# Start-up of the step kernel: splitting the first copies between ScalarE and VectorE, quartering the first weight piece, reordering the first projection, and filler matmuls on TensorE

A Trainium2 kernel in raw Bass, reviewed for correctness before it was run.

## The reference

~~~python
import jax, jax.numpy as jnp
from jax import lax
import numpy as np
D_MODEL = 1024
BATCH = 1
SEQ = 256
DEPTH = 2
DEC_BATCH = 8
DEC_SEQ = 1
PAST_LEN = 2048
PAGE_SIZE = 128
N_HEADS = 8
HEAD_K = D_MODEL // N_HEADS
HEAD_V = D_MODEL // N_HEADS
CHUNK = 32
CONV_W = 3
D_FF = 7 * D_MODEL // 2
N_EXPERTS = 8
TOP_K = 2
N_EVEN = (DEPTH + 1) // 2
N_ODD = DEPTH // 2
EPS = 1e-6
kernel_name = "hgrn2_shortconv_moe_hybrid_step"
F32 = jnp.float32
def rmsnorm(x, g):
    xf = x.astype(F32)
    y = xf * lax.rsqrt(jnp.mean(xf * xf, axis=-1, keepdims=True) + EPS) * g.astype(F32)
    return y.astype(x.dtype)
def hgrn2_features(xn, w_in, lb):
    bs, t, _ = xn.shape
    q, fl, v, gate = jnp.split(xn @ w_in, 4, axis=-1)
    q = jax.nn.silu(q.astype(F32)).reshape(bs, t, N_HEADS, HEAD_K)
    f = lb + (1.0 - lb) * jax.nn.sigmoid(fl.astype(F32))
    logf = jnp.log(f).reshape(bs, t, N_HEADS, HEAD_K)
    k = (1.0 - f).reshape(bs, t, N_HEADS, HEAD_K)
    v = v.astype(F32).reshape(bs, t, N_HEADS, HEAD_V)
    return q, k, v, logf, gate
def hgrn2_chunked(q, k, v, logf):
    bs, t = q.shape[:2]
    n = t // CHUNK
    def to_chunks(a):
        return a.reshape(bs, n, CHUNK, N_HEADS, a.shape[-1]).swapaxes(0, 1)
    G = jnp.cumsum(to_chunks(logf), axis=2)
    mask = jnp.tril(jnp.ones((CHUNK, CHUNK), dtype=bool))
    def step(S, xs):
        qc, kc, vc, Gc = xs
        g_last = Gc[:, -1]
        q_in = qc * jnp.exp(Gc)
        k_in = kc * jnp.exp(-Gc)
        A = jnp.where(mask, jnp.einsum('bthk,bshk->bhts', q_in, k_in), 0.0)
        o = jnp.einsum('bhts,bshv->bthv', A, vc) + jnp.einsum('bthk,bhkv->bthv', q_in, S)
        k_dec = kc * jnp.exp(g_last[:, None] - Gc)
        S = jnp.exp(g_last)[..., None] * S + jnp.einsum('bshk,bshv->bhkv', k_dec, vc)
        return S, o
    S0 = jnp.zeros((bs, N_HEADS, HEAD_K, HEAD_V), F32)
    S, o = lax.scan(step, S0, (to_chunks(q), to_chunks(k), to_chunks(v), G))
    o = o.swapaxes(0, 1).reshape(bs, t, N_HEADS, HEAD_V)
    return o, S
def hgrn2_recurrent(q, k, v, logf, S0):
    def step(S, xs):
        qt, kt, vt, lft = xs
        S = jnp.exp(lft)[..., None] * S + kt[..., None] * vt[..., None, :]
        return S, jnp.einsum('bhk,bhkv->bhv', qt, S)
    S, o = lax.scan(step, S0.astype(F32), tuple(a.swapaxes(0, 1) for a in (q, k, v, logf)))
    return o.swapaxes(0, 1), S
def hgrn2_out(o, gate, g_norm, w_out, dtype):
    bs, t = o.shape[:2]
    o = o * lax.rsqrt(jnp.mean(o * o, axis=-1, keepdims=True) + EPS)
    o = o.reshape(bs, t, D_MODEL) * g_norm.astype(F32) * jax.nn.silu(gate.astype(F32))
    return o.astype(dtype) @ w_out
def short_conv_mix(xn, buf, w_in, conv_w, w_out):
    b, c, h = jnp.split(xn @ w_in, 3, axis=-1)
    u = c * h
    u_ext = jnp.concatenate([buf.astype(u.dtype), u], axis=1)
    t = u.shape[1]
    y = conv_w[0] * u_ext[:, 0:t]
    for j in range(1, CONV_W):
        y = y + conv_w[j] * u_ext[:, j:j + t]
    return (b * y) @ w_out, u_ext[:, -(CONV_W - 1):]
def swiglu(x, w1, w3, w2):
    return (jax.nn.silu(x @ w1) * (x @ w3)) @ w2
def moe_swiglu(x, router, w1, w3, w2):
    bs, t, d = x.shape
    xt = x.reshape(-1, d)
    logits = (xt @ router).astype(F32)
    top_v, top_i = lax.top_k(logits, TOP_K)
    gates = jax.nn.softmax(top_v, axis=-1)
    combine = jnp.sum(jax.nn.one_hot(top_i, N_EXPERTS, dtype=F32) * gates[..., None], axis=1)
    out = jnp.zeros(xt.shape, F32)
    for e in range(N_EXPERTS):
        out = out + combine[:, e:e + 1] * swiglu(xt, w1[e], w3[e], w2[e]).astype(F32)
    return out.astype(x.dtype).reshape(bs, t, d)
def setup_inputs(seed: int = 0) -> dict:
    key = jax.random.key(seed)
    ks = jax.random.split(key, 20)
    n = lambda k, s, sc: jax.random.normal(k, s, F32) * sc
    D = D_MODEL
    return {
        "x_prompt": n(ks[0], (BATCH, SEQ, D), 1.0),
        "x_sample": n(ks[1], (DEC_BATCH, DEC_SEQ, D), 1.0),
        "state_hgrn": n(ks[2], (DEC_BATCH, N_EVEN, N_HEADS, HEAD_K, HEAD_V), 0.5),
        "state_conv": n(ks[3], (DEC_BATCH, N_ODD, CONV_W - 1, D), 1.0),
        "norm_mix": 1.0 + n(ks[4], (DEPTH, D), 0.02),
        "norm_ffn": 1.0 + n(ks[5], (DEPTH, D), 0.02),
        "norm_final": 1.0 + n(ks[6], (D,), 0.02),
        "hgrn_w_in": n(ks[7], (N_EVEN, D, 4 * D), D ** -0.5),
        "hgrn_lb": n(ks[8], (DEPTH + 1, D), 0.1),
        "hgrn_g_norm": 1.0 + n(ks[9], (N_EVEN, D), 0.02),
        "hgrn_w_out": n(ks[10], (N_EVEN, D, D), D ** -0.5),
        "conv_w_in": n(ks[11], (N_ODD, D, 3 * D), D ** -0.5),
        "conv_w": n(ks[12], (N_ODD, CONV_W, D), CONV_W ** -0.5),
        "conv_w_out": n(ks[13], (N_ODD, D, D), D ** -0.5),
        "ffn_w1": n(ks[14], (N_EVEN, D, D_FF), D ** -0.5),
        "ffn_w3": n(ks[15], (N_EVEN, D, D_FF), D ** -0.5),
        "ffn_w2": n(ks[16], (N_EVEN, D_FF, D), D_FF ** -0.5),
        "moe_router": n(ks[17], (N_ODD, D, N_EXPERTS), D ** -0.5),
        "moe_w1": n(ks[18], (N_ODD, N_EXPERTS, D, D_FF), D ** -0.5),
        "moe_w3": n(jax.random.fold_in(ks[19], 0), (N_ODD, N_EXPERTS, D, D_FF), D ** -0.5),
        "moe_w2": n(jax.random.fold_in(ks[19], 1), (N_ODD, N_EXPERTS, D_FF, D), D_FF ** -0.5),
    }
def reference(x_prompt, x_sample, state_hgrn, state_conv, norm_mix, norm_ffn, norm_final,
              hgrn_w_in, hgrn_lb, hgrn_g_norm, hgrn_w_out, conv_w_in, conv_w, conv_w_out,
              ffn_w1, ffn_w3, ffn_w2, moe_router, moe_w1, moe_w3, moe_w2):
    lb_all = jnp.cumsum(jax.nn.softmax(hgrn_lb.astype(F32), axis=0), axis=0)
    xp, xs = x_prompt, x_sample
    hgrn_p, hgrn_s, conv_p, conv_s = [], [], [], []
    for i in range(DEPTH):
        j = i // 2
        if i % 2 == 0:
            xn = rmsnorm(xp, norm_mix[i])
            q, k, v, lf, gate = hgrn2_features(xn, hgrn_w_in[j], lb_all[i])
            o, S = hgrn2_chunked(q, k, v, lf)
            xp = xp + hgrn2_out(o, gate, hgrn_g_norm[j], hgrn_w_out[j], xp.dtype)
            hgrn_p.append(S.astype(xp.dtype))
            xn = rmsnorm(xs, norm_mix[i])
            q, k, v, lf, gate = hgrn2_features(xn, hgrn_w_in[j], lb_all[i])
            o, S = hgrn2_recurrent(q, k, v, lf, state_hgrn[:, j])
            xs = xs + hgrn2_out(o, gate, hgrn_g_norm[j], hgrn_w_out[j], xs.dtype)
            hgrn_s.append(S.astype(state_hgrn.dtype))
            xp = xp + swiglu(rmsnorm(xp, norm_ffn[i]), ffn_w1[j], ffn_w3[j], ffn_w2[j])
            xs = xs + swiglu(rmsnorm(xs, norm_ffn[i]), ffn_w1[j], ffn_w3[j], ffn_w2[j])
        else:
            zero_buf = jnp.zeros((xp.shape[0], CONV_W - 1, D_MODEL), xp.dtype)
            y, buf = short_conv_mix(rmsnorm(xp, norm_mix[i]), zero_buf, conv_w_in[j], conv_w[j], conv_w_out[j])
            xp = xp + y
            conv_p.append(buf)
            y, buf = short_conv_mix(rmsnorm(xs, norm_mix[i]), state_conv[:, j], conv_w_in[j], conv_w[j], conv_w_out[j])
            xs = xs + y
            conv_s.append(buf.astype(state_conv.dtype))
            xp = xp + moe_swiglu(rmsnorm(xp, norm_ffn[i]), moe_router[j], moe_w1[j], moe_w3[j], moe_w2[j])
            xs = xs + moe_swiglu(rmsnorm(xs, norm_ffn[i]), moe_router[j], moe_w1[j], moe_w3[j], moe_w2[j])
    y_prompt = rmsnorm(xp, norm_final)
    y_sample = rmsnorm(xs, norm_final)
    state_hgrn_prompt = jnp.stack(hgrn_p, axis=1)
    state_hgrn_sample = jnp.stack(hgrn_s, axis=1)
    state_conv_prompt = jnp.stack(conv_p, axis=1)
    state_conv_sample = jnp.stack(conv_s, axis=1)
    return (y_prompt, y_sample, state_hgrn_prompt, state_hgrn_sample, state_conv_prompt, state_conv_sample)
_drawn_inputs = setup_inputs
def setup_inputs(seed=0):
    import zlib
    import numpy as np
    out = dict(_drawn_inputs(seed))
    spreads = {}
    factors = {}
    for name, (base, spread) in spreads.items():
        noise = np.random.default_rng([zlib.crc32(name.encode()), seed]).standard_normal(out[name].shape)
        drawn = base * np.exp(spread * noise) if base else spread * noise
        out[name] = __import__('jax').numpy.asarray(drawn.astype(out[name].dtype))
    for name, factor in factors.items():
        out[name] = (out[name] * factor).astype(out[name].dtype)
    return out
~~~

## The kernel before

This version passed the check below.

Parts that the change does not touch are left out, as marked.

~~~python
from contextlib import ExitStack
import concourse.bass as bass
from concourse import mybir
ALU = mybir.AluOpType
ACT = mybir.ActivationFunctionType
AX = mybir.AxisListType
F32 = mybir.dt.float32
F32R = mybir.dt.float32r
BF16 = mybir.dt.bfloat16
I32 = mybir.dt.int32
P = 128
EPS = 1e-6
RAW = 3
SPLIT = 3
AHEAD = SPLIT - 1
SPLIT_M = 6
AHEAD_M = SPLIT_M - 1
def build(nc, x_prompt, x_sample, state_hgrn, state_conv, norm_mix, norm_ffn, norm_final,
          hgrn_w_in, hgrn_lb, hgrn_g_norm, hgrn_w_out, conv_w_in, conv_w, conv_w_out,
          ffn_w1, ffn_w3, ffn_w2, moe_router, moe_w1, moe_w3, moe_w2,
          y_prompt, y_sample, hgrn_prompt, hgrn_sample, conv_prompt, conv_sample):
    D = x_prompt.shape[2]
    TP = x_prompt.shape[1]
    B = x_sample.shape[0]
    T = TP + B
    DT = D // P
    BLK = TP // P
    TT = BLK + 1
    CH = 32
    CPB = P // CH
    NC = TP // CH
    FF = ffn_w1.shape[2]
    FW = 512
    FB = FF // FW
    E = moe_router.shape[2]
    CW = 4096
    PW = CW // 2
    rows = [P] * BLK + [B]
    C_IN, C_OUT = 0, 8
    C_FFN = C_OUT + 2
    C_CIN = C_FFN + 3 * FB
    C_COUT = C_CIN + 6
    C_MOE = C_COUT + 2
    JOB = 3 * FB
    SLOTS = 3 * P
    IN_ORDER = [2, 0, 4, 3, 1, 5, 6, 7]
    NORMS = ["mix0", "ffn0", "mix1"]
    CIN_ORDER = [2, 3, 4, 5, 0, 1]
# ... lines 49 to 51 left out
    with ExitStack() as ctx:
        top = [(nc.sbuf_base + 63) // 64 * 64]
        def at(name, shape, dt, offset):
            return nc.alloc_sbuf_tensor_at(name, shape, dt, offset=offset)
        def size(shape, dt):
# ... lines 57 to 81 left out
        VN = {"mix0": 0, "mix1": 8, "ffn0": 16, "ffn1": 24, "final": 32, "lb0": 40, "lb1": 48,
              "lb2": 56, "gn": 64, "cw0": 72, "cw1": 80, "cw2": 88}
        NV = 96
# ... lines 85 to 90 left out
        BR = 3 * 32
# ... lines 92 to 113 left out
        HALF = size([P, 4, T], F32)
        SLOT_OF, NTH_IN = (0, 1, 0, 1, 2, 3, 0, 1), (1, 1, 2, 2, 1, 1, 3, 3)
# ... lines 116 to 137 left out
        UE = 2 + TP + 3 * B
# ... lines 139 to 152 left out
        NS = 3 * E
# ... lines 154 to 165 left out
        xg_rows = nc.dram_tensor("xg_rows", (E * SLOTS, D), F32).ap()
        y_rows = nc.dram_tensor("y_rows", (E * SLOTS, D), F32).ap()
        FILL = E * SLOTS // (FB - 1)
# ... lines 169 to 173 left out
        Q = [ctx.enter_context(nc.psum_tensor(f"Q{i}", [P, 4, 512], F32)) for i in range(2)]
        sems = {}
        def sem(name):
            if name not in sems:
                sems[name] = ctx.enter_context(nc.semaphore(name))
# ... lines 179 to 192 left out
        QA, QB = Q[place["up0"][0]], Q[place["up1"][0]]
# ... lines 194 to 200 left out
        def quad_free(name):
            return sem(f"quad_free{place[name][0]}")
        def before_quad(eng, name):
            _, nth = place[name]
            if nth:
                eng.wait_ge(quad_free(name), 2 * nth)
        def let_go(name):
            return quad_free(name)
        raw_loaded = [[sem(f"raw_loaded{i}_{half}") for half in range(2)] for i in range(RAW)]
        hi_done, lo_done, used = sem("hi_done"), sem("lo_done"), sem("pieces_used")
        OBANK = (0, 1, 3)
# ... lines 212 to 247 left out
        def _(sp):
            def chunk(n, src, slot=None):
# ... lines 250 to 253 left out
                for half in range(2):
                    if not isinstance(n, int) or n >= RAW:
                        sp.wait_ge(lo_done, n * 2 - (2 * RAW - 1 - half))
                    ks = slice(k // 2 * half, k // 2 * (half + 1))
                    sp.dma_start(dst[:, ks, :], src[:, ks, :]).then_inc(raw_loaded[slot][half], 16)
            sp.dma_start(xrows[:, 0:BLK, :], x_prompt[0].rearrange("(b p) d -> p b d", p=P)
                         ).then_inc(sem("x_loaded"), 16)
# ... lines 261 to 273 left out
            def out_chunk(c):
                n = C_OUT + c
                for half in range(2):
                    sp.wait_ge(lo_done, n * 2 - (2 * RAW - 1 - half))
                    sp.dma_start(raw[:, n % RAW, PW * half:PW * (half + 1)].rearrange("p (k w) -> p k w", k=4),
                                 kp(hgrn_w_out[0])[:, 4 * c:4 * c + 4, FW * half:FW * (half + 1)]
                                 ).then_inc(raw_loaded[n % RAW][half], 16)
            def in_state(h):
                if h in (0, 4):
# ... lines 283 to 380 left out
        def _(pool):
            g = nc.gpsimd
            made = sem("pool_made")
            g.memset(ident[:, :], 0.0).then_inc(made, 1)
            g.memset(ones[:, :], 1.0).then_inc(made, 1)
            g.memset(causal[:, :], 1.0).then_inc(made, 1)
            g.memset(before[:, :], 1.0).then_inc(made, 1)
            g.memset(eps[:, :], EPS).then_inc(made, 1)
            g.iota(iota[:, :], [[1, P]], base=0, channel_multiplier=0,
                   allow_small_or_imprecise_dtypes=True).then_inc(made, 1)
            pool.wait_ge(made, 6)
            g.affine_select(out=ident[:, :], in_=ident[:, :], compare_op=ALU.not_equal, fill=1.0,
# ... lines 393 to 404 left out
            pool.wait_ge(made, 10)
            pool.wait_ge(sem("xl_mix0"), DT)
            for pad in kpad + vpad:
                g.memset(pad[:, :, :], 0.0).then_inc(sem("pads_cleared"), 1)
# ... lines 409 to 492 left out
        def _(act):
            a = nc.scalar
            emitted = [0]
            def hi(p, slot, half, buf):
                n3 = (p // 2) // RAW + 1 if isinstance(p, int) else None
                if n3 is not None:
                    act.wait_ge(raw_loaded[slot][half], 16 * n3)
                    if p >= SPLIT:
                        act.wait_ge(used, p - SPLIT + 1)
                a.activation(whi[:, buf, :], raw[:, slot, PW * half:PW * (half + 1)],
                             ACT.Copy).then_inc(hi_done, 1)
            def split_to(p):
                while emitted[0] < p:
                    q = emitted[0]
                    hi(q, (q // 2) % RAW, q % 2, q % SPLIT)
                    emitted[0] += 1
            def step(p):
                split_to(p + 1 + AHEAD)
                act.wait_ge(used, p + 1)
            def squares(which, j):
                act.wait_ge(sem("x_ready_" + which), j + 1)
                a.activation(squares_of(which)[0][:, 4 * j:4 * j + 4, :], xT[:, 4 * j:4 * j + 4, :], ACT.Square
                             ).then_inc(sem("squared"), 1)
            def high_half(which, j):
                act.wait_ge(sem("x_ready_" + which), j + 1)
                for d in range(4 * j, 4 * j + 4):
                    n = VN[which] + d
                    a.activation(xh[:, d, :], xT[:, d, :], ACT.Copy, scale=vecs[:, n:n + 1]
                                 ).then_inc(sem("xh_" + which), 1)
            def root(which):
                act.wait_ge(sem("squares_summed"), NORMS.index(which) + 1)
                a.activation(rs[:, :], ss_bank(which)[:, 0:T], ACT.Sqrt, bias=eps[:, :],
                             scale=1.0 / D).then_inc(sem("norm_rooted"), 1)
            act.wait_ge(sem("x_turned"), 1)
            a.activation(xT[:, 0:4, :], quad("x0")[:, :, 0:T], ACT.Copy).then_inc(sem("x_ready_mix0"), 1)
            act.wait_ge(sem("x_ready_mix0"), 1)
            act.sem_inc(let_go("x0"), 2)
            split_to(1)
            act.wait_ge(sem("x_turned"), 2)
            a.activation(xT[:, 4:8, :], quad("x1")[:, :, 0:T], ACT.Copy).then_inc(sem("x_ready_mix0"), 1)
            act.wait_ge(sem("x_ready_mix0"), 2)
            act.sem_inc(let_go("x1"), 2)
            act.wait_ge(sem("vec_turned"), 1)
            a.activation(vecs[:, :], quad("vec")[:, 0, 0:NV], ACT.Copy).then_inc(sem("vecs_copied"), 1)
            act.wait_ge(sem("vecs_copied"), 1)
            high_half("mix0", 0)
            a.activation(bufT[:, :, :, :].rearrange("p d b r -> p (d b r)"),
                         quad("vec")[:, 1, 0:2 * B * DT], ACT.Copy).then_inc(sem("vecs_copied"), 1)
            act.wait_ge(sem("vecs_copied"), 2)
            act.sem_inc(let_go("vec"), 2)
            high_half("mix0", 1)
            squares("mix0", 0)
            squares("mix0", 1)
            split_to(1 + AHEAD)
            act.wait_ge(sem("lb_shifted"), 1)
            a.activation(lbs[:, 0:3, :], lbs[:, 0:3, :], ACT.Exp).then_inc(sem("lb_exp"), 1)
            root("mix0")
            def keys_values_rows(g):
                act.wait_ge(sem(f"turned{g}"), 1)
                if g:
                    act.wait_ge(sem("o_mm"), 2 * g)
                for tile, bank, name in ((vtok, 0, "vtok_ready"), (ktok, 2, "ktok_ready")):
                    a.activation(tile[:, :, :, :].rearrange("p b h v -> p b (h v)"),
                                 quad(f"rec{g}")[:, bank:bank + 2, :], ACT.Copy).then_inc(sem(name), 1)
            def first_state(g):
                act.wait_ge(sem("d_mm"), g * BLK + 1)
                a.activation(U[:, 0, :, :].rearrange("p h v -> p (h v)"), quad(f"rec{g}")[:, 0, :], ACT.Copy
                             ).then_inc(sem("u_ready"), 4)
            def last_state(g):
                act.wait_ge(sem("final_state"), g + 1)
                act.dma_start(hgrn_prompt[0, 0, 4 * g:4 * g + 4].rearrange("h k v -> k h v"),
                              U[:, NC - 1, :, :]).then_inc(sem("prompt_state_out"), 16)
            def pad_high(g):
                act.wait_ge(sem("ts_turned"), g + 1)
                q = quad(f"rec{g}")
                for tile, bank in ((ks[g], 2), (vs[g], 3)):
                    a.activation(tile[:, :, :].rearrange("b h v -> b (h v)"), q[0:BR, bank, :], ACT.Copy
                                 ).then_inc(sem("kv_high"), 1)
            def squares_o(g, b):
# ... lines 572 to 577 left out
            def root_o(g, b):
                act.wait_ge(sem("o_summed"), 3 * g + b + 1)
                a.activation(sums_of(oroot, g, b), sums_of(osum, g, b), ACT.Sqrt, bias=eps[:, :],
                             scale=1.0 / P).then_inc(sem("o_rooted"), 1)
            def high_out(g, b):
                if b == 0:
                    act.wait_ge(used, 2 * C_IN + 15 + g)
                act.wait_ge(sem("gated"), 3 * g + b + 1)
                h4 = slice(4 * g, 4 * g + 4)
                a.activation(xh[:, h4, tokens(b)], z[:, h4, tokens(b)], ACT.Copy).then_inc(sem("xh_out"), 1)
            def gate_fn(c):
                fn = (ACT.Silu, ACT.Sigmoid, None, ACT.Silu)[IN_ORDER[c] // 2]
# ... lines 590 to 592 left out
            def forget(j):
                act.wait_ge(sem("z_ready"), 2 * j + 1)
                act.wait_ge(sem("lb_ready"), 1)
                for h in range(4 * j, 4 * j + 4):
                    a.activation(z[:, DT + h, :], z[:, DT + h, :], ACT.Identity, bias=lbs[:, 4, h:h + 1],
                                 scale=lbs[:, 5, h:h + 1]).then_inc(sem("f_ready"), 1)
            def decays(j):
                act.wait_ge(sem("f_ready"), 4 * j + 4)
                a.activation(pa[:, 4 * j:4 * j + 4, :], z[:, DT + 4 * j:DT + 4 * j + 4, :], ACT.Copy
                             ).then_inc(sem("pa_copied"), 1)
            def keys(j):
                act.wait_ge(sem("f_ready"), 4 * j + 4)
                a.activation(kk[:, 4 * j:4 * j + 4, :], z[:, DT + 4 * j:DT + 4 * j + 4, :], ACT.Identity,
                             bias=ones[:, 0:1], scale=-1.0).then_inc(sem("kk_ready"), 1)
            split_to(4)
            split_to(5)
# ... lines 609 to 675 left out
            def ffn_high(b, w2_used, fh=fh):
                act.wait_ge(sem("fx_ready"), b + 1)
                if w2_used is not None:
                    act.wait_ge(used, w2_used)
                a.activation(fh[:, :, :], fx[:, :, :], ACT.Copy).then_inc(sem("fh_ready"), 1)
            def hi_rel(base, reg):
                n = base // 2
                act.wait_ge(raw_loaded[n % RAW][base % 2], (reg + (n // RAW + 1)) * 16)
                act.wait_ge(used, reg * 6 + (base - SPLIT + 1))
                a.activation(whi[:, base % SPLIT, :],
                             raw[:, n % RAW, PW * (base % 2):PW * (base % 2 + 1)],
                             ACT.Copy).then_inc(hi_done, 1)
            split_to(P0 + 4)
            ffn_silu(0)
# ... lines 690 to 719 left out
            for j in range(2):
# ... lines 721 to 725 left out
                if j == 0:
                    act.wait_ge(sem("cg_turned"), 1)
                    a.activation(cgr[:, :].rearrange("r (j n) -> r j n", j=2), quad("cg")[0:2 + B, 0:2, :],
                                 ACT.Copy).then_inc(sem("cg_rows"), 1)
                    act.wait_ge(sem("cg_rows"), 1)
                    act.sem_inc(let_go("cg"), 2)
# ... lines 732 to 736 left out
            def hi_m(k, q0, q1, reg=None):
                for q in range(q0, q1):
# ... lines 739 to 741 left out
                    if reg is not None:
                        loads, free = loads + reg, free + reg * 6
                    act.wait_ge(raw_loaded[n % RAW][q % 2], loads * 16)
                    act.wait_ge(used, free)
                    a.activation(bufs(q)[0], raw[:, n % RAW, PW * (q % 2):PW * (q % 2 + 1)],
                                 ACT.Copy).then_inc(hi_done, 1)
            def early(q):
                if q < SPLIT:
# ... lines 750 to 783 left out
            def gathered_half(half):
                act.wait_ge(sem("xg_turned"), half + 1)
                a.activation(xgh[:, 4 * half:4 * half + 4, :].rearrange("p d s -> p (d s)"),
                             Q[0][:, 2 + half, :], ACT.Copy).then_inc(sem("xgh_ready"), 1)
            def gathered(k):
                act.wait_ge(sem("xg_turned"), k + 2)
                act.wait_ge(used, k * (2 * JOB) + (M0 - 4))
                a.activation(xgh[:, :, :].rearrange("p (j d) s -> p j (d s)", j=2), Q[1][:, 2:4, :],
                             ACT.Copy).then_inc(sem("xgh_ready"), 1)
            gathered_half(0)
            gathered_half(1)
# ... lines 795 to 855 left out
            for t in range(TT):
# ... lines 857 to 861 left out
                a.activation(tk[0:r, 12, t:t + 1], tk[0:r, 12, t:t + 1], ACT.Sqrt, bias=eps[0:r, :],
                             scale=1.0 / D).then_inc(sem("rt_final"), 1)
        @block.vector
        def _(dve):
            v = nc.vector
            emitted = [0]
            chained = [0]
            def then(ins):
# ... lines 870 to 872 left out
            def lo_ins(slot, half, high, low):
                v.tensor_tensor(low, raw[:, slot, PW * half:PW * (half + 1)],
                                high.bitcast(F32), ALU.subtract).then_inc(lo_done, 1)
            def split_to(p):
                while emitted[0] < p:
                    q = emitted[0]
                    dve.wait_ge(hi_done, q + 1)
                    lo_ins((q // 2) % RAW, q % 2, whi[:, q % SPLIT, :], wlo[:, q % SPLIT, :])
                    emitted[0] += 1
            def step(p):
                split_to(p + 1 + AHEAD)
                dve.wait_ge(used, p + 1)
            def vec(name, d):
                return vecs[:, VN[name] + d:VN[name] + d + 1]
            def half_ready(which):
                dve.sem_inc(sem("x_ready_" + which), 1)
            def low_half(which, j):
                for d in range(4 * j, 4 * j + 4):
                    dve.wait_ge(sem("xh_" + which), d + 1)
                    v.scalar_tensor_tensor(out=xl[:, d, :], in0=xT[:, d, :], scalar=vec(which, d),
                                           in1=xh[:, d, :].bitcast(F32), op0=ALU.mult, op1=ALU.subtract
                                           ).then_inc(sem("xl_" + which), 1)
            def low_cout(j):
                dve.wait_ge(sem("xh_cout"), j + 1)
                v.tensor_tensor(xl[:, 4 * j:4 * j + 4, :], xn[:, 4 * j:4 * j + 4, :],
                                xh[:, 4 * j:4 * j + 4, :].bitcast(F32), ALU.subtract
                                ).then_inc(sem("xl_cout"), 1)
            def add_squares(which, j):
                dve.wait_ge(sem("squared"), 2 * NORMS.index(which) + j + 1)
                q, r = squares_of(which)
                n = 4 * j
                then(v.tensor_tensor(q[:, n:n + 2, :], q[:, n:n + 2, :], q[:, n + 2:n + 4, :], ALU.add))
                v.tensor_tensor(r[:, j, :], q[:, n, :], q[:, n + 1, :], ALU.add
                                ).then_inc(sem("squares_added"), 1)
            def root_inverse(which):
                dve.wait_ge(sem("norm_rooted"), NORMS.index(which) + 1)
                dve.sem_inc(let_go("ss_" + which), 2)
                then(v.reciprocal(rstd[:, :], rs[:, :]))
            rstd4 = rstd[:, :].unsqueeze(1).to_broadcast([P, 4, T])
            split_to(1)
            dve.wait_ge(sem("vecs_copied"), 1)
            low_half("mix0", 0)
            low_half("mix0", 1)
            add_squares("mix0", 0)
            add_squares("mix0", 1)
            split_to(2)
            l = [vecs[:, VN[f"lb{i}"]:VN[f"lb{i}"] + DT] for i in range(3)]
            then(v.tensor_tensor(lbs[:, 3, :], l[0], l[1], ALU.max))
            then(v.tensor_tensor(lbs[:, 3, :], lbs[:, 3, :], l[2], ALU.max))
            for i in range(3):
                ins = v.tensor_tensor(lbs[:, i, :], l[i], lbs[:, 3, :], ALU.subtract)
                then(ins)
            dve.sem_inc(sem("lb_shifted"), 1)
            split_to(1 + AHEAD)
            dve.wait_ge(sem("lb_exp"), 1)
            then(v.tensor_tensor(lbs[:, 3, :], lbs[:, 0, :], lbs[:, 1, :], ALU.add))
            then(v.tensor_tensor(lbs[:, 3, :], lbs[:, 3, :], lbs[:, 2, :], ALU.add))
            then(v.reciprocal(lbs[:, 3, :], lbs[:, 3, :]))
            then(v.tensor_tensor(lbs[:, 4, :], lbs[:, 0, :], lbs[:, 3, :], ALU.mult))
            then(v.tensor_scalar(lbs[:, 5, :], lbs[:, 4, :], -1.0, 1.0, ALU.mult, ALU.add))
            dve.sem_inc(sem("lb_ready"), 1)
            root_inverse("mix0")
            zq, zf, zg = z[:, 0:DT, :], z[:, DT:2 * DT, :], z[:, 3 * DT:4 * DT, :]
            def scale_in(c):
                n = 4 * IN_ORDER[c]
                dve.wait_ge(used, 2 * C_IN + 2 * c + 2)
                then(v.tensor_tensor(z[:, n:n + 4, :], quad(f"in{c}")[:, :, 0:T], rstd4, ALU.mult))
                dve.sem_inc(sem("z_scaled"), 1)
                dve.sem_inc(let_go(f"in{c}"), 2)
            def half(t, j):
                return t[:, 4 * j:4 * j + 4, :]
            def products(j):
                flat = "p h t -> p (h t)"
# ... lines 946 to 955 left out
            def inverses(j, i):
                hs_ = slice(4 * j + 2 * i, 4 * j + 2 * i + 2)
                then(v.reciprocal(pb[:, hs_, :], pa[:, hs_, :]))
            def chunks(t, c0, c1):
# ... lines 960 to 989 left out
            def pad_low(g):
                for n, (t_, r0, bank) in enumerate(((ks[g], 64, 2), (vs[g], 32, 3))):
                    dve.wait_ge(sem("kv_high"), 2 * g + n + 1)
                    rows_ = t_[r0:r0 + 32, :, :].rearrange("b h v -> b (h v)")
                    v.tensor_tensor(rows_, quad(f"rec{g}")[r0:r0 + 32, bank, :], rows_.bitcast(F32),
                                    ALU.subtract).then_inc(sem("kv_low"), 1)
            def states(g, c0, c1):
                dve.wait_ge(sem("o_mm"), 2 * g)
# ... lines 998 to 1054 left out
            def low_out(g, b):
                dve.wait_ge(sem("xh_out"), 3 * g + b + 1)
                h4 = slice(4 * g, 4 * g + 4)
                v.tensor_tensor(xl[:, h4, tokens(b)], z[:, h4, tokens(b)], xh[:, h4, tokens(b)].bitcast(F32),
                                ALU.subtract).then_inc(sem("xl_out"), 1)
            dve.wait_ge(sem("router_loaded"), 16)
            then(v.tensor_tensor(router[:, :, :], router[:, :, :],
# ... lines 1062 to 1182 left out
            def lo_rel(base, reg):
                n = base // 2
                dve.wait_ge(hi_done, reg * 6 + (base + 1))
                lo_ins(n % RAW, base % 2, whi[:, base % SPLIT, :], wlo[:, base % SPLIT, :])
            def ffn_scale(b, last):
# ... lines 1188 to 1313 left out
            dve.sem_inc(sem("x_ready_ffn1"), 1)
            dve.wait_ge(hi_done, 2 * C_MOE + 1)
            lo_ins(0, 0, *bufs(0))
            dve.wait_ge(sem("conv_out"), 48)
# ... lines 1318 to 1365 left out
            def early(q):
                dve.wait_ge(hi_done, 2 * C_MOE + q + 1)
                lo_ins((q // 2) % RAW, q % 2, *bufs(q))
            def dispatch(t):
# ... lines 1370 to 1373 left out
            def gathered_half(half):
                dve.wait_ge(sem("xgh_ready"), half + 1)
                v.tensor_tensor(xgl[:, 4 * half:4 * half + 4, :].rearrange("p d s -> p (d s)"),
                                Q[0][:, 2 + half, :],
                                xgh[:, 4 * half:4 * half + 4, :].rearrange("p d s -> p (d s)").bitcast(F32),
                                ALU.subtract).then_inc(sem("xgl_ready"), 1)
            def gathered(k):
                dve.wait_ge(sem("xgh_ready"), k + 2)
                v.tensor_tensor(xgl[:, :, :].rearrange("p (j d) s -> p j (d s)", j=2),
                                Q[1][:, 2:4, :],
                                xgh[:, :, :].rearrange("p (j d) s -> p j (d s)", j=2).bitcast(F32),
                                ALU.subtract).then_inc(sem("xgl_ready"), 1)
            dve.wait_ge(sem("rank_mm"), 1)
            rk = quad("route")[:, 0, 0:TT * E].rearrange("p (t e) -> p t e", e=E)
# ... lines 1388 to 1430 left out
            def lo_m(k, q0, q1, reg=None):
                for q in range(q0, q1):
                    w = k * (2 * JOB) + (M0 + q + 1)
                    dve.wait_ge(hi_done, w if reg is None else w + reg * 6)
                    lo_ins((q // 2) % RAW, q % 2, *bufs(q))
            def mul(nth, last):
# ... lines 1437 to 1446 left out
            def body(k, e, row, ahead):
                pk = k * (2 * JOB) + M0
                kb = k * FB
                def low(nth):
                    dve.wait_ge(sem("hth_ready"), nth + 1)
                    v.tensor_tensor(htl[:, :, :].rearrange("p a s -> p (a s)"), Q[0][:, 2, :],
                                    hth[:, :, :].rearrange("p a s -> p (a s)").bitcast(F32),
                                    ALU.subtract).then_inc(sem("htl_ready"), 1)
                with dve.Fori(0, FB - 2) as i:
                    q = AHEAD_M + 4
# ... lines 1457 to 1472 left out
                    mul(kb + FB, pk + (6 * FB + 2))
                    lo_m(k, q + 10, q + 12)
                else:
                    low(kb + (FB - 1))
            jobs(dve, head, body)
            dve.wait_ge(sem("xr_ready"), 2 * TT)
            dve.wait_ge(sem("gfin_loaded"), 16)
            for t in range(TT):
                r = rows[t]
                dve.wait_ge(sem(f"returned{t}"), 32)
                then(v.scalar_tensor_tensor(out=back1[0:r, t, :], in0=back1[0:r, t, :],
                                            scalar=tk[0:r, 6, t:t + 1], in1=xr[0:r, t, :],
                                            op0=ALU.mult, op1=ALU.add))
                then(v.scalar_tensor_tensor(out=back1[0:r, t, :], in0=back2[0:r, t, :],
                                            scalar=tk[0:r, 7, t:t + 1], in1=back1[0:r, t, :],
                                            op0=ALU.mult, op1=ALU.add))
                dve.sem_inc(sem("combined"), 1)
            for t in range(TT):
                r = rows[t]
                dve.wait_ge(sem("rt_final"), t + 1)
                then(v.reciprocal(tk[0:r, 13, t:t + 1], tk[0:r, 12, t:t + 1]))
                v.scalar_tensor_tensor(out=yrows[0:r, t, :], in0=back1[0:r, t, :],
                                       scalar=tk[0:r, 13, t:t + 1], in1=gfin[0:r, :],
                                       op0=ALU.mult, op1=ALU.mult).then_inc(sem(f"y_rows{t}"), 1)
        @block.tensor
        def _(pe):
            t_ = nc.tensor
            pe.wait_ge(sem("consts"), 1)
            pe.wait_ge(sem("x_loaded"), 32)
            for j in range(2):
                for d in range(4):
                    for t in range(TT):
                        r = rows[t]
                        mm = t_.transpose(quad(f"x{j}")[:, d, P * t:P * t + r],
                                          xrows[0:r, t, P * (4 * j + d):P * (4 * j + d + 1)],
                                          ident[0:r, 0:r])
                mm.then_inc(sem("x_turned"), 1)
            pe.wait_ge(sem("small_loaded"), 16 * 7)
            before_quad(pe, "vec")
            t_.transpose(quad("vec")[:, 0, 0:NV], vrows[:, :], ident[0:NV, 0:NV])
            for d in range(DT):
                mm = t_.transpose(quad("vec")[:, 1, 2 * B * d:2 * B * (d + 1)],
                                  brows[:, P * d:P * (d + 1)], ident[0:2 * B, 0:2 * B])
            mm.then_inc(sem("vec_turned"), 1)
            def sum_squares(which):
                before_quad(pe, "ss_" + which)
                pe.wait_ge(sem("squares_added"), 2 * NORMS.index(which) + 2)
                for j in range(2):
                    mm = t_.matmul(ss_bank(which)[:, 0:T], ones[:, :],
                                   squares_of(which)[1][:, j, :], start=(j == 0),
                                   stop=(j == 1))
                mm.then_inc(sem("squares_summed"), 1)
            def three(out, w, lo, wslice, xhi, xlo, start, stop, **kw):
                t_.matmul(out, w[wslice], xhi, start=start, stop=False, **kw)
                t_.matmul(out, w[wslice], xlo, start=False, stop=False, **kw)
                return t_.matmul(out, lo[wslice], xhi, start=False, stop=stop, **kw)
            def project(n, name, ready, norm=None, between=None, per_half=1, at=2, groups=None):
                before_quad(pe, name)
                for half in range(2):
                    p = 2 * n + half
                    pe.wait_ge(lo_done, p + 1)
                    if ready:
                        pe.wait_ge(sem(ready), (half + 1) * per_half)
                    mm = project_half(p % SPLIT, half, quad(name), norm if half else None, at, groups if half else None)
                    mm.then_inc(used, 1)
                    if half == 0 and between:
                        between()
            def project_half(buf, half, q, norm=None, at=2, groups=None):
                for j in range(4):
                    if j == at and norm:
                        sum_squares(norm)
                    for k in range(4):
                        kt = 4 * half + k
                        c = k * FW + j * P
                        mm = three(q[:, j, 0:T], whi, wlo,
                                   (slice(None), buf, slice(c, c + P)), xh[:, kt, :], xl[:, kt, :],
                                   kt == 0, kt == DT - 1)
                    if groups and j < 3:
                        mm.then_inc(sem(groups), 1)
# ... lines 1552 to 1555 left out
            def scores(g):
                if g:
                    pe.wait_ge(sem("gated"), 2)
                else:
                    before_quad(pe, "rec0")
                pe.wait_ge(sem("k_in_ready"), g + 1)
                pe.wait_ge(sem("q2_ready"), g + 1)
                for b in range(BLK):
                    for h in range(4):
                        tok = slice(P * b, P * (b + 1))
                        mm = t_.matmul(rec(g)[:, b, P * h:P * (h + 1)],
                                       pb[:, 4 * g + h, tok], zq[:, 4 * g + h, tok],
                                       start=True, stop=True)
                mm.then_inc(sem(f"a_mm{g}"), 1)
            def turn_pads(g):
# ... lines 1571 to 1614 left out
            def outer(u):
# ... lines 1616 to 1621 left out
                t_.matmul(rec(g)[:, 2, :], ks[g][:, h % 4, :],
                          vbd[g][:, j, :, :].rearrange("b c v -> b (c v)"),
                          start=True, stop=True).then_inc(sem("outer_mm"), 1)
            def read_state(h):
                g = h // 4
# ... lines 1627 to 1630 left out
                for b in range(B):
                    m, j = b // 4, b % 4
                    mm = t_.matmul(rec(g)[CH * j:CH * j + 2, 3, P * (h % 4):P * (h % 4 + 1)],
                                   qs[:, h, b, 1 - m:3 - m], st_of(h)[:, b, :], start=(m == 0), stop=(m == 1),
                                   skip_group_check=True)
                mm.then_inc(sem("state_read"), 1)
            def turn_o(g, b):
# ... lines 1638 to 1642 left out
            def in_groups(c, half, j0, j1):
                p = 2 * (C_IN + c) + half
                if j0 == 0:
                    pe.wait_ge(lo_done, p + 1)
                    if half == 0:
                        before_quad(pe, f"in{c}")
                for j in range(j0, j1):
                    for k in range(4):
                        kt, w = 4 * half + k, k * FW + j * P
                        mm = three(quad(f"in{c}")[:, j, 0:T], whi, wlo,
                                   (slice(None), p % SPLIT, slice(w, w + P)), xh[:, kt, :], xl[:, kt, :],
                                   kt == 0, kt == DT - 1)
                if j1 == 4:
                    mm.then_inc(used, 1)
            def out_groups(j, half, i0, i1):
                p = 2 * (C_OUT + j) + half
                if i0 == 0:
                    before_quad(pe, f"out{j}{half}")
                    pe.wait_ge(lo_done, p + 1)
                    pe.wait_ge(sem("xl_out"), 3 * j + 3)
                for i in range(i0, i1):
                    for k in range(4):
                        w = k * FW + i * P
                        mm = three(quad(f"out{j}{half}")[:, i, 0:T], whi, wlo,
                                   (slice(None), p % SPLIT, slice(w, w + P)), xh[:, 4 * j + k, :],
                                   xl[:, 4 * j + k, :], k == 0, k == 3)
                if i1 == 4:
                    mm.then_inc(used, 1)
            project(C_IN, "in0", "xl_mix0", "mix0", per_half=4, at=0)
            project(C_IN + 1, "in1", None)
            project(C_IN + 2, "in2", None)
            project(C_IN + 3, "in3", None)
            in_groups(4, 0, 0, 4)
            turn_pads(0)
            in_groups(4, 1, 0, 1)
            scores(0)
            in_groups(4, 1, 1, 3)
            turn_kv(0)
            in_groups(4, 1, 3, 4)
            keys_values(0, 0)
            in_groups(5, 0, 0, 4)
            keys_values(0, 1)
            in_groups(5, 1, 0, 4)
            outer(0)
            readout(0, 0)
            outer(1)
            in_groups(6, 0, 0, 2)
            outer(2)
            read_state(0)
            in_groups(6, 0, 2, 4)
            outer(3)
            in_groups(6, 1, 0, 1)
            read_state(1)
            in_groups(6, 1, 1, 3)
            outer(4)
            in_groups(6, 1, 3, 4)
# ... lines 1699 to 1742 left out
            def up(q, base, reg):
                for half in range(2):
                    p = base + half
                    if reg is None:
                        pe.wait_ge(lo_done, p + 1)
                        pe.wait_ge(sem("xl_ffn0"), 4 * half + 4)
                    else:
                        pe.wait_ge(lo_done, reg * 6 + (p + 1))
                    norm = "ffn0" if reg is None and q == 0 and half == 1 else None
                    project_half(p % SPLIT, half, (QA, QB)[q], norm).then_inc(used, 1)
            def down(base, b, reg, fh=fh, fl=fl):
                pe.wait_ge(lo_done, base + 2 if reg is None else reg * 6 + (base + 2))
                pe.wait_ge(sem("fl_ready"), b + 1)
                for j in range(2):
# ... lines 1757 to 1787 left out
            def last_down(base):
                pe.wait_ge(sem("fl_ready"), FB)
                for half in range(2):
                    pe.wait_ge(lo_done, base + half + 1)
                    for j in range(2):
                        pe.wait_ge(sem("x_added"), 2 * FB - 1 + j)
# ... lines 1794 to 1873 left out
            def piece(k, q, reg):
                w = k * (2 * JOB) + (M0 + q + 1)
                pe.wait_ge(lo_done, w if reg is None else w + reg * 6)
            def up_m(bank, k, q, reg, first=False):
                for half in range(2):
# ... lines 1879 to 1964 left out
_INS = ["x_prompt", "x_sample", "state_hgrn", "state_conv", "norm_mix", "norm_ffn", "norm_final",
        "hgrn_w_in", "hgrn_lb", "hgrn_g_norm", "hgrn_w_out", "conv_w_in", "conv_w", "conv_w_out",
        "ffn_w1", "ffn_w3", "ffn_w2", "moe_router", "moe_w1", "moe_w3", "moe_w2"]
_OUTS = [(1, 256, 1024), (8, 1, 1024), (1, 1, 8, 128, 128), (8, 1, 8, 128, 128), (1, 1, 2, 1024),
         (8, 1, 2, 1024)]
def kernel(**inputs):
# ... lines 1971 to 1976 left out
    for name in _INS:
        a = _np.ascontiguousarray(inputs[name])
        arrays[f"in_{name}"] = a
        args.append(nc.dram_tensor(f"in_{name}", a.shape, _mybir.dt.from_np(a.dtype), kind="ExternalInput").ap())
    for i, shape in enumerate(_OUTS):
        args.append(nc.dram_tensor(f"out_{i}", shape, _mybir.dt.float32, kind="ExternalOutput").ap())
# ... lines 1983 to 1986 left out
~~~

## The change

The change shortens the time to the first projection. VectorE now evacuates the second half of the turned prompt and the small vectors while ScalarE does the first half. The first weight piece is split into high and low parts in two quarters, and the first projection runs with the contraction tile outermost, so each tile starts as soon as its operands exist. Filler matmuls of `ones` by `ones` keep TensorE active while it would otherwise wait, so that its clock is already raised when real work arrives.

~~~diff
--- before.py
+++ after.py
@@ -522,26 +522,36 @@
             def root(which):
                 act.wait_ge(sem("squares_summed"), NORMS.index(which) + 1)
                 a.activation(rs[:, :], ss_bank(which)[:, 0:T], ACT.Sqrt, bias=eps[:, :],
                              scale=1.0 / D).then_inc(sem("norm_rooted"), 1)
+            def high_one(d):
+                n = VN["mix0"] + d
+                a.activation(xh[:, d, :], xT[:, d, :], ACT.Copy, scale=vecs[:, n:n + 1]
+                             ).then_inc(sem("xh_mix0"), 1)
+            def first_quarter(i):
+                n = slice(PW // 2 * i, PW // 2 * (i + 1))
+                act.wait_ge(raw_loaded[0][0], 16)
+                a.activation(whi[:, 0, n], raw[:, 0, n], ACT.Copy
+                             ).then_inc(sem("quarter_split") if i == 0 else hi_done, 1)
             act.wait_ge(sem("x_turned"), 1)
             a.activation(xT[:, 0:4, :], quad("x0")[:, :, 0:T], ACT.Copy).then_inc(sem("x_ready_mix0"), 1)
             act.wait_ge(sem("x_ready_mix0"), 1)
             act.sem_inc(let_go("x0"), 2)
-            split_to(1)
-            act.wait_ge(sem("x_turned"), 2)
-            a.activation(xT[:, 4:8, :], quad("x1")[:, :, 0:T], ACT.Copy).then_inc(sem("x_ready_mix0"), 1)
-            act.wait_ge(sem("x_ready_mix0"), 2)
-            act.sem_inc(let_go("x1"), 2)
+            first_quarter(0)
+            act.wait_ge(sem("vecs_copied"), 1)
+            high_one(0)
+            high_one(1)
+            first_quarter(1)
+            high_one(2)
+            high_one(3)
+            emitted[0] = 1
+            split_to(2)
+            high_half("mix0", 1)
             act.wait_ge(sem("vec_turned"), 1)
-            a.activation(vecs[:, :], quad("vec")[:, 0, 0:NV], ACT.Copy).then_inc(sem("vecs_copied"), 1)
-            act.wait_ge(sem("vecs_copied"), 1)
-            high_half("mix0", 0)
             a.activation(bufT[:, :, :, :].rearrange("p d b r -> p (d b r)"),
                          quad("vec")[:, 1, 0:2 * B * DT], ACT.Copy).then_inc(sem("vecs_copied"), 1)
             act.wait_ge(sem("vecs_copied"), 2)
             act.sem_inc(let_go("vec"), 2)
-            high_half("mix0", 1)
             squares("mix0", 0)
             squares("mix0", 1)
             split_to(1 + AHEAD)
             act.wait_ge(sem("lb_shifted"), 1)
@@ -908,15 +918,40 @@
                 dve.wait_ge(sem("norm_rooted"), NORMS.index(which) + 1)
                 dve.sem_inc(let_go("ss_" + which), 2)
                 then(v.reciprocal(rstd[:, :], rs[:, :]))
             rstd4 = rstd[:, :].unsqueeze(1).to_broadcast([P, 4, T])
-            split_to(1)
+            def low_one(d):
+                dve.wait_ge(sem("xh_mix0"), d + 1)
+                v.scalar_tensor_tensor(out=xl[:, d, :], in0=xT[:, d, :], scalar=vec("mix0", d),
+                                       in1=xh[:, d, :].bitcast(F32), op0=ALU.mult, op1=ALU.subtract
+                                       ).then_inc(sem("xl_mix0"), 1)
+            def first_quarter(i):
+                n = slice(PW // 2 * i, PW // 2 * (i + 1))
+                if i == 0:
+                    dve.wait_ge(sem("quarter_split"), 1)
+                else:
+                    dve.wait_ge(hi_done, 1)
+                v.tensor_tensor(wlo[:, 0, n], raw[:, 0, n], whi[:, 0, n].bitcast(F32), ALU.subtract
+                                ).then_inc(sem("quarter_split") if i == 0 else lo_done, 1)
+            dve.wait_ge(sem("x_turned"), 2)
+            dve.wait_ge(sem("x_ready_mix0"), 1)
+            v.tensor_copy(xT[:, 4:8, :], quad("x1")[:, :, 0:T]).then_inc(sem("x_ready_mix0"), 1)
+            dve.wait_ge(sem("x_ready_mix0"), 2)
+            dve.sem_inc(let_go("x1"), 2)
+            dve.wait_ge(sem("vec_turned"), 1)
+            v.tensor_copy(vecs[:, :], quad("vec")[:, 0, 0:NV]).then_inc(sem("vecs_copied"), 1)
+            first_quarter(0)
             dve.wait_ge(sem("vecs_copied"), 1)
-            low_half("mix0", 0)
+            low_one(0)
+            low_one(1)
+            first_quarter(1)
+            low_one(2)
+            low_one(3)
+            emitted[0] = 1
+            split_to(2)
             low_half("mix0", 1)
             add_squares("mix0", 0)
             add_squares("mix0", 1)
-            split_to(2)
             l = [vecs[:, VN[f"lb{i}"]:VN[f"lb{i}"] + DT] for i in range(3)]
             then(v.tensor_tensor(lbs[:, 3, :], l[0], l[1], ALU.max))
             then(v.tensor_tensor(lbs[:, 3, :], lbs[:, 3, :], l[2], ALU.max))
             for i in range(3):
@@ -1496,8 +1531,13 @@
                                        op0=ALU.mult, op1=ALU.mult).then_inc(sem(f"y_rows{t}"), 1)
         @block.tensor
         def _(pe):
             t_ = nc.tensor
+            def keep_busy(n):
+                for _ in range(n):
+                    t_.matmul(quad("x1")[:, 3, 272:400], ones[:, :], ones[:, :], start=True, stop=True)
+            pe.wait_ge(sem("pool_made"), 2)
+            keep_busy(26)
             pe.wait_ge(sem("consts"), 1)
             pe.wait_ge(sem("x_loaded"), 32)
             for j in range(2):
                 for d in range(4):
@@ -1513,8 +1553,9 @@
             for d in range(DT):
                 mm = t_.transpose(quad("vec")[:, 1, 2 * B * d:2 * B * (d + 1)],
                                   brows[:, P * d:P * (d + 1)], ident[0:2 * B, 0:2 * B])
             mm.then_inc(sem("vec_turned"), 1)
+            keep_busy(10)
             def sum_squares(which):
                 before_quad(pe, "ss_" + which)
                 pe.wait_ge(sem("squares_added"), 2 * NORMS.index(which) + 2)
                 for j in range(2):
@@ -1667,9 +1708,22 @@
                                    (slice(None), p % SPLIT, slice(w, w + P)), xh[:, 4 * j + k, :],
                                    xl[:, 4 * j + k, :], k == 0, k == 3)
                 if i1 == 4:
                     mm.then_inc(used, 1)
-            project(C_IN, "in0", "xl_mix0", "mix0", per_half=4, at=0)
+            before_quad(pe, "in0")
+            for kt in range(DT):
+                if kt % 4 == 0:
+                    pe.wait_ge(sem("quarter_split"), 2) if kt == 0 else pe.wait_ge(lo_done, 2)
+                elif kt == 2:
+                    pe.wait_ge(lo_done, 1)
+                pe.wait_ge(sem("xl_mix0"), kt + 1)
+                for j in range(4):
+                    c = (kt % 4) * FW + j * P
+                    mm = three(quad("in0")[:, j, 0:T], whi, wlo, (slice(None), kt // 4, slice(c, c + P)),
+                               xh[:, kt, :], xl[:, kt, :], kt == 0, kt == DT - 1)
+                if kt % 4 == 3:
+                    mm.then_inc(used, 1)
+            sum_squares("mix0")
             project(C_IN + 1, "in1", None)
             project(C_IN + 2, "in2", None)
             project(C_IN + 3, "in3", None)
             in_groups(4, 0, 0, 4)
~~~

## The check

The check is the build for the chip, then a run in the instruction-level simulator with its race detector on. The run must end, and the outputs must be finite and agree with the reference within bounds. The ways it can end:

A. it passes
B. a data race: two accesses to the same memory (SBUF, PSUM or DRAM) that nothing orders, a PSUM bank conflict among them
C. a semaphore race: a wait that different increments can meet, or an increment or clear that is not ordered with a wait and can change what the wait sees
D. deadlock or hang: instructions wait on each other for ever, whether the build finds the cycle, the simulator stops, or the run times out
E. NaN or inf turns up in an output or on the way
F. wrong values: finite, but they differ from the reference by more than the check allows
G. a read of memory that was never written or still holds another tile's data, or an access out of bounds
H. the build refuses the kernel: no space, an operand or instruction that the hardware rules do not allow, or a check of the builder such as low-precision accumulation
I. the chip stops the program with an error

## The review, before the run

**Filler matmuls and bank 3 of `quad("x1")`.** This is the riskiest place. `keep_busy` writes `quad("x1")[:, 3, 272:400]`. The transposes of x1 fill columns 0 to 263 of the same bank (T = 264), so no bytes overlap.

- The first call, `keep_busy(26)`, runs before the transposes on the same engine and nothing reads the bank yet.
- The second call, `keep_busy(10)`, follows `mm.then_inc(sem("vec_turned"), 1)`. VectorE reads the bank in `v.tensor_copy(xT[:, 4:8, :], quad("x1")[:, :, 0:T])`.
- That copy starts once `x_turned` is 2 and `x_ready_mix0` is 1. It ends with `dve.sem_inc(let_go("x1"), 2)`.
- TensorE does not wait for that release before the second filler. Its last waits are `small_loaded` and `before_quad(pe, "vec")`. The first wait after the filler is `before_quad(pe, "in0")`.

Whether `before_quad(pe, "vec")` covers the copy depends on `place`, which is not shown. If vec follows x0 in Q[0], it waits only for ScalarE's release of x0, and the x0 copy before that release is also what meets the `x_ready_mix0` wait of the VectorE copy.

The times then overlap. The copy takes about (120 + 1056)/0.96, roughly 1.2 µs, and reaches bank 3 in its last quarter, from about 0.9 µs. Nine small transposes should take about half a microsecond, and ten fp32 matmuls follow.

The Trainium skill's page "PSUM — Partial Sum Buffer" says that a TensorE write and a VectorE read in one bank and quadrant collide even at disjoint columns. Choosing columns past T avoids the bytes but not the bank. If vec instead follows x1 in Q[1], the release of x1 comes first and the filler is safe. Stepping around x1's columns suggests x1 was expected to be live.

**Filler source.** `pe.wait_ge(sem("pool_made"), 2)` is met by the memsets of `ident` and `ones`, in Pool order. No visible line rewrites `ones`. `start=True` clears written bits and leaves x1's data.

**`x_ready_mix0`.** ScalarE raises it to 1. VectorE waits for 1 before its copy raises it to 2. `high_half("mix0", 1)` and `squares("mix0", 1)` wait for 2. Safe.

**`vecs_copied` and release of vec.** VectorE's copy makes it 1. ScalarE waits for 1 before `high_one(0)`, and its `bufT` copy makes it 2. `let_go("vec")` follows the wait for 2, so both readers are done. Safe.

**Quarters.**
- PW/2 is 1024 columns, which is two slices of FW = 512. Tiles kt = 0, 1 need quarter 0; kt = 2, 3 need quarter 1.
- `quarter_split` goes to 1 (ScalarE), then to 2 (VectorE, after waiting for 1). TensorE waits for 2.
- Quarter 1 raises `hi_done` to 1, then `lo_done` to 1, and kt = 2 waits for that. kt = 4 waits for `lo_done` 2. `emitted[0] = 1` keeps later counts unchanged.
- SP reloads raw slot 0, half 0, at `lo_done` 1. Both ScalarE reads precede it through VectorE's waits. VectorE's first quarter precedes it by in-order completion, as other counts here assume.

**First projection.** The four `j` groups are interleaved, but each has its own bank, so `start` at kt = 0 clears only its own. `used` still rises by 2. The operands of tile kt are covered by `xl_mix0` at kt + 1, which transitively covers `xh`. The weight slices match `project_half`.

**Deadlock.** ScalarE waits for VectorE's vector copy, VectorE for `vec_turned`, and TensorE for x0's release, which comes earlier. `split_to(2)` needs no `used`. `sum_squares` after in0 needs `squares_added` and, through `before_quad`, the earlier releases of its quad. No cycle found.

**Moved `bufT` copy.** It now follows `high_half("mix0", 1)`. VectorE's wait on `squared` still comes after it.

**Numerics.** The products are the same, and each bank accumulates them in the same order.

Least trusted: the second `keep_busy` against VectorE's copy of x1.

A 0.23, B 0.64, C 0.04, D 0.03, E 0.01, F 0.01, G 0.02, H 0.02, I 0.00

Forecast: B

## The result

The version failed with a data race.

~~~text
PsumBankConflict: PSUM bank conflict (core 0): DVE READ(Q1) and the earlier PE WRITE(Q1) both use PSUM bank 7, partitions 0-31, and nothing orders them: the earlier instruction is PE instruction #64 and engine DVE is only synchronized with PE instructions through #50. Two engines may not access one 2048-byte PSUM bank within the same 32-partition quadrant at the same time, reads included and whether or not their bytes overlap (here partitions 0-127 on PE and 0-127 on DVE): the bank is one single-ported RAM per partition and the hardware does not arbitrate. On trn2 the NEFF runs to completion and NRT reports TRAINIUM_NC_ERROR_TYPE_PSUM_COLLISION (NRT_EXEC_COMPLETED_WITH_ERR, code 1004), a colliding read can return corrupted data and a colliding Activation or DVE write is mostly dropped; measured for every pairing of a PE write, an Activation read or write and a DVE read or write in one block, clean across quadrants and across banks. Order the two with a semaphore wait, or put them on different banks. (neuron-cc's scheduler fences such pairs, in a pass concourse does not run; Tile serializes the accesses to each PSUM bank.)
Prior Instruction I-3399 :  PE Matmult out=[dt.float32@Q1_set+1808:[[2048, 128], [1, 128]]] in=[dt.float32@ones_57_set:[[128, 128], [1, 128]], dt.float32@ones_57_set:[[128, 128], [1, 128]]] start_tensor_calc=True stop_tensor_calc=True tile_size=(128, 128) tile_position=(0, 0) 
Current Instruction I-1976 : DVE TensorCopy wait:S[x_ready_mix0]>=1 out=[dt.float32@xT_52_set+1056:[[2112, 128], [1, 1056]]] in=[dt.float32@Q1_set:[[2048, 128], [512, 4], [1, 264]]]  update:S[x_ready_mix0]++1
~~~

## The repair

A later version passed the same check. Against the failing version:

~~~diff
--- before.py
+++ after.py
@@ -1526,41 +1526,41 @@
                 r = rows[t]
                 dve.wait_ge(sem("rt_final"), t + 1)
                 then(v.reciprocal(tk[0:r, 13, t:t + 1], tk[0:r, 12, t:t + 1]))
                 v.scalar_tensor_tensor(out=yrows[0:r, t, :], in0=back1[0:r, t, :],
                                        scalar=tk[0:r, 13, t:t + 1], in1=gfin[0:r, :],
                                        op0=ALU.mult, op1=ALU.mult).then_inc(sem(f"y_rows{t}"), 1)
         @block.tensor
         def _(pe):
             t_ = nc.tensor
-            def keep_busy(n):
+            def keep_busy(n, out):
                 for _ in range(n):
-                    t_.matmul(quad("x1")[:, 3, 272:400], ones[:, :], ones[:, :], start=True, stop=True)
+                    t_.matmul(out, ones[:, :], ones[:, :], start=True, stop=True)
             pe.wait_ge(sem("pool_made"), 2)
-            keep_busy(26)
+            keep_busy(26, quad("x1")[:, 3, 272:400])
             pe.wait_ge(sem("consts"), 1)
             pe.wait_ge(sem("x_loaded"), 32)
             for j in range(2):
                 for d in range(4):
                     for t in range(TT):
                         r = rows[t]
                         mm = t_.transpose(quad(f"x{j}")[:, d, P * t:P * t + r],
                                           xrows[0:r, t, P * (4 * j + d):P * (4 * j + d + 1)],
                                           ident[0:r, 0:r])
                 mm.then_inc(sem("x_turned"), 1)
             pe.wait_ge(sem("small_loaded"), 16 * 7)
             before_quad(pe, "vec")
             t_.transpose(quad("vec")[:, 0, 0:NV], vrows[:, :], ident[0:NV, 0:NV])
             for d in range(DT):
                 mm = t_.transpose(quad("vec")[:, 1, 2 * B * d:2 * B * (d + 1)],
                                   brows[:, P * d:P * (d + 1)], ident[0:2 * B, 0:2 * B])
             mm.then_inc(sem("vec_turned"), 1)
-            keep_busy(10)
+            keep_busy(10, quad("vec")[:, 2, 0:P])
             def sum_squares(which):
                 before_quad(pe, "ss_" + which)
                 pe.wait_ge(sem("squares_added"), 2 * NORMS.index(which) + 2)
                 for j in range(2):
                     mm = t_.matmul(ss_bank(which)[:, 0:T], ones[:, :],
                                    squares_of(which)[1][:, j, :], start=(j == 0),
                                    stop=(j == 1))
                 mm.then_inc(sem("squares_summed"), 1)
             def three(out, w, lo, wslice, xhi, xlo, start, stop, **kw):
~~~

## Why

**The fault.** Two lines that the change added meet in one PSUM bank with no order between them:

- TensorE: `keep_busy(10)` after the `vec` transposes. Each matmul writes `quad("x1")[:, 3, 272:400]`.
- VectorE: `v.tensor_copy(xT[:, 4:8, :], quad("x1")[:, :, 0:T])`, which reads all four banks of the same quad.

The message names this pair. The write is at `Q1_set+1808`, and 3·512 + 272 = 1808, so it is the filler. The read is `[512, 4], [1, 264]` from `Q1_set`, the `tensor_copy` with T = 264. Bank 7 is the fourth bank of Q1, counted after the four of Q0. The columns (272 to 399 against 0 to 263) do not overlap, but they share one bank on the same partitions, and the conflict is per bank and quadrant.

**What orders them.** VectorE waits for `x_turned` at 2 before the copy. If only matmuls and transposes are counted, from 1, the numbers fit:

- first filler: #1 to #26;
- 2·4·3 = 24 x transposes: #27 to #50, the last raising `x_turned` to 2;
- 1 + 8 `vec` transposes: #51 to #59;
- second filler: #60 to #69.

So "only synchronized with PE instructions through #50" is the `x_turned` wait, and #64 is the fifth matmul of the second filler.

In the other direction TensorE would have to wait for the end of that copy before the second filler, for instance through `dve.sem_inc(let_go("x1"), 2)`. It waits only for `small_loaded` and `before_quad(pe, "vec")`. The line that fills `place` is left out above. The message shows that the `vec` wait did not cover the release of x1, which fits `vec` lying in Q0, behind x0. Then x0's copy both frees TensorE to go on and meets the `x_ready_mix0` wait of VectorE's copy.

**The repair.** `keep_busy` gains an `out` argument, and the second call becomes `keep_busy(10, quad("vec")[:, 2, 0:P])`. This line removes the fault:

- TensorE already owns that quad, because `before_quad(pe, "vec")` precedes it.
- The data of `vec` lie in banks 0 and 1. VectorE reads `quad("vec")[:, 0, 0:NV]` and ScalarE reads `quad("vec")[:, 1, 0:2 * B * DT]`. No line shown reads bank 2 while `vec` holds the quad.
- Later matmuls into that quad come after the filler on the same engine.

The filler therefore no longer enters a bank that another engine may be reading. This is a cure, since the shared bank itself is gone, and the repaired version passed the check.

The first call keeps its target, `quad("x1")[:, 3, 272:400]`. It was never at fault, since it precedes the transposes on TensorE and `x_turned` covers it. The new parameter of `keep_busy` only carries the address. The quarter split, the first projection and the moved copies stay as they were in the lines shown, and the passing run clears them as far as this check goes.

**Not settled.** No times are printed. "Earlier" does not say how long the two would overlap.

## On a chip

Yes, whenever the two accesses meet in time: the skill page "PSUM — Partial Sum Buffer" reports a TensorE write against a VectorE read in one bank and quadrant as a hardware error with status 1004 and mostly wrong data for the reader, disjoint columns included. The shared bank is the fourth of the copy, so the wrong data would be expected in `xT[:, 7, :]`, the last tile of the second half of the turned prompt. Whether the timing on a chip would bring them together is not run.

## The review in hindsight

The review named the fault and its letter. The deciding step was to look past the column arithmetic and follow the release: "TensorE does not wait for that release before the second filler." It then kept the one unseen fact, the quad that `vec` takes, as an explicit condition: "If vec follows x0 in Q[0], it waits only for ScalarE's release of x0". The message agrees with that branch.

One weakness is the estimate of overlap. "Nine small transposes should take about half a microsecond" rests on no quoted line or page, and the verdict did not need it. The tool objected because nothing orders the two instructions, and the waits show that without any times.

Clearing the first filler was right as well: it lies inside the range up to #50 that the `x_turned` wait covers. The closures of the quarter split, `vecs_copied`, the first projection and the deadlock question held too, since the repaired version passed with those lines unchanged.

## What to carry to other kernels

When filler or scratch matmuls are added, check the whole PSUM bank they write, because columns that no reader touches do not separate two engines in one bank and quadrant. Check each call site on its own: the same target was safe before the transposes and unsafe after them, once another engine had been handed the bank. Before choosing a bank, check that any other engine's read or write of it is ordered with the fillers, and that it holds no open accumulation group, nor data still needed in the fillers' output columns, since a `start=True` matmul clears the bank's written bits in the quadrants it writes and overwrites its output columns.
